# Two-layer decoder: gated recurrence, then rotary attention, each followed by feed-forward

A Trainium2 kernel in Tile, and a series of changes to it. Each change is traced through the code, then its result is given.

The kernel processes 1056 token columns in three blocks (`BL`) through a recurrent layer and an attention layer, each followed by a gated feed-forward part in `ffn`. Weights and activations are split into a high and a low float32r part, and `mm_fm` and `mm_tm` add three products per tile in PSUM on the tensor engine, while the vector and scalar engines evacuate, normalise and square, and GPSIMD adds up the squares. Output projections, norms and feed-forward tails are Python generators such as `outproj` and `postnorm`; `go`, `step` and the `plan` tables decide the order in which their instructions enter the program. Tiles share a few slots per tag (four `mm`, four `tmp`, three `acc`, two `xo` in pool `tp`, one `mixb`), and a slot returns once every access to its tile is done. Semaphores come from the recorded reads and writes, so what code order must ensure is that no tile waits for a slot whose holder needs that tile, or one queued behind it, to proceed.

## The inputs

The reference program's inputs, by name, type and shape:

~~~text
x_prompt: float32 [1, 1024, 1024]
x_sample: float32 [1, 32, 1024]
state_hgrn: float32 [1, 1, 8, 128, 128]
cache_k: float32 [1, 128, 4, 64]
cache_v: float32 [1, 128, 4, 64]
norm_mix_pre: float32 [2, 1024]
norm_mix_post: float32 [2, 1024]
norm_ffn_pre: float32 [2, 1024]
norm_ffn_post: float32 [2, 1024]
w_ffn_in: float32 [2, 1024, 5632]
w_ffn_out: float32 [2, 2816, 1024]
w_a_in: float32 [1, 1024, 4096]
a_lower_bound: float32 [2, 1024]
a_out_norm: float32 [1, 8, 128]
w_a_out: float32 [1, 1024, 1024]
kv_norm: float32 [1024]
w_kv: float32 [1024, 512]
w_b_q: float32 [1, 1024, 1024]
b_sinks: float32 [1, 16]
w_b_out: float32 [1, 1024, 1024]
~~~

## The kernel

This version passes the check below. Parts that the changes do not touch are left out, as marked.

~~~python
import numpy as np
from contextlib import ExitStack, nullcontext
import concourse.bass as bass
import concourse.bacc as bacc
import concourse.tile as tile
from concourse import bass_utils, mybir
F32 = mybir.dt.float32
F32R = mybir.dt.float32r
BF16 = mybir.dt.bfloat16
I32 = mybir.dt.int32
U8 = mybir.dt.uint8
AF = mybir.ActivationFunctionType
ALU = mybir.AluOpType
AX = mybir.AxisListType
PSUM = bass.MemoryType.PSUM
D = 1024
KT = 8
NP = 1024
NS = 32
NT = NP + NS
BL = [(0, 384), (384, 384), (768, 288)]
NB = 3
EPS = 1e-6
NF = 22
FBLK = [2, 4, 4, 4, 4, 4]
NEG = -1.0e38
PV = {n: 8 * i for i, n in enumerate(
    ["mix_pre0", "mix_post0", "ffn_pre0", "ffn_post0", "mix_pre1", "mix_post1", "ffn_pre1", "ffn_post1",
     "kv", "a_out", "lb0", "lb1"])}
def _masks():
    s = np.arange(128)[:, None]
    m = np.zeros((128, 704), np.float32)
    def level(group, unit, off, cols):
        w = 0
        for G in range(128 // group):
            for (b, delta) in cols:
                for i in range(unit):
                    t = G * group + b * unit + i
                    ok = (s // group == G) & ((s % group) // unit == b - delta)
                    m[:, off + w] = ok[:, 0]
                    w += 1
        return off + w
    o = level(4, 1, 0, [(0, 0), (1, 0), (2, 0), (3, 0), (1, 1), (2, 1), (3, 1), (2, 2), (3, 2), (3, 3)])
    rest = [(1, 1), (2, 1), (3, 1), (2, 2), (3, 2), (3, 3)]
    o = level(16, 4, o, rest)
    o = level(64, 16, o, rest)
    assert o == 704
    return m
def build(nc, tc, I, O):
    ctx = ExitStack()
    mult, add, sub, mn = ALU.mult, ALU.add, ALU.subtract, ALU.min
    cp = ctx.enter_context(tc.tile_pool(name="cp", bufs=1))
    xp = ctx.enter_context(tc.tile_pool(name="xp", bufs=1))
    tp = ctx.enter_context(tc.tile_pool(name="tp", bufs=1))
    pm = ctx.enter_context(tc.tile_pool(name="pm", bufs=4, space=PSUM))
    wp = ctx.enter_context(tc.tile_pool(name="wp", bufs=1))
    def pool(name, side="left"):
        p = tc.tile_pool(name=name, bufs=1, reuse_waits="tile", side=side)
        return p, p.__enter__()
    def close(p):
        p.__exit__(None, None, None)
    def tt(tag, bufs):
        return tp.tile([128, 384], F32, tag=tag, name=tag, bufs=bufs)
    def mmps():
        return pm.tile([128, 512], F32, tag="mm", name="mm")
    def tmp(bufs=4):
        return tp.tile([128, 384], F32, tag="tmp", name="tmp", bufs=bufs)
    ident = cp.tile([128, 128], F32, name="ident")
    nc.sync.dma_start(ident, I["ident"])
    pv = cp.tile([128, 96], F32, name="pv")
    nc.sync.dma_start(pv, I["pv"])
    ones = cp.tile([128, 128], F32, name="ones")
    nc.vector.memset(ones, 1.0)
    def pcol(name, k):
        c = PV[name] + k
        return pv[:, c:c + 1]
    def wunit(src, scale=None, lo=None):
        st = wp.tile([128, 1024], F32, tag="wst", name="wst", bufs=2)
        nc.sync.dma_start(st, src)
        wh = wp.tile([128, 1024], F32R, tag="wh", name="wh", bufs=4)
        wl = wp.tile([128, 1024], F32R, tag="wl", name="wl", bufs=4)
        if scale is not None:
            name, k0 = scale
            for k in range(4):
                s = slice(k * 256, k * 256 + 256)
                nc.scalar.activation(st[:, s], st[:, s], AF.Copy, scale=pcol(name, k0 + k))
        nc.scalar.copy(wh, st)
        (lo or nc.vector).tensor_tensor(wl, st, wh.bitcast(F32), sub)
        return wh, wl
    def wpair(arr, i, scale=None, lo=None):
        return [wunit(arr[2 * i + k], None if scale is None else (scale, 4 * k), lo) for k in range(2)]
    last_mm = [None]
    def mm_fm(ps, W, units, col, ah, al, nk=4, width=256, k_off=0):
        n = len(units) * nk * 3
        i = 0
        for u, (wh, wl) in enumerate(units):
            for k in range(nk):
                c = k * width + col
                h, l = wh[:, c:c + 128], wl[:, c:c + 128]
                a, b = ah(k_off + u * nk + k), al(k_off + u * nk + k)
                for (w, x) in ((h, a), (h, b), (l, a)):
                    last_mm[0] = nc.tensor.matmul(ps[:, :W], w, x, start=i == 0, stop=i == n - 1)
                    i += 1
    def mm_tm(ps, rows, units, xh, xl, t0):
        n = 24
        i = 0
        for u, (wh, wl) in enumerate(units):
            for k in range(4):
                h, l = wh[:, k * 256:k * 256 + 256], wl[:, k * 256:k * 256 + 256]
                kt = u * 4 + k
                a, b = xh[:, kt, t0:t0 + rows], xl[:, kt, t0:t0 + rows]
                for (x, w) in ((a, h), (b, h), (a, l)):
                    last_mm[0] = nc.tensor.matmul(ps[:rows, :256], x, w, start=i == 0, stop=i == n - 1)
                    i += 1
    def after_dense():
        return nullcontext() if last_mm[0] is None else tc.issue_after(last_mm[0].ins)
    def newton(dst, ss, n, cnt, wtag):
        v = tp.tile([128, n], F32, tag=wtag + "v", name="nv", bufs=2)
        t = tp.tile([128, n], F32, tag=wtag + "t", name="nt", bufs=2)
        nc.vector.tensor_scalar(v, ss, 1.0 / cnt, EPS, mult, add)
        nc.vector.tensor_scalar(dst.bitcast(I32), v.bitcast(I32), -0.5, float(0x5f3759df), mult, add)
        nc.vector.tensor_scalar(v, v, -0.5, None, mult)
        for _ in range(3):
            nc.vector.tensor_tensor(t, dst, dst, mult)
            nc.vector.tensor_tensor(t, t, v, mult)
            nc.vector.scalar_tensor_tensor(dst, t, 1.5, dst, add, mult)
    def newacc(b):
        acc = tt("acc", 3)
        if BL[b][1] < 384:
            nc.gpsimd.memset(acc[:, BL[b][1]:], 1.0)
        return acc
    def sq_acc(acc, W, src, first):
        if first:
            nc.scalar.activation(acc[:, :W], src, AF.Square)
        else:
            q = tmp()
            nc.scalar.activation(q[:, :W], src, AF.Square)
            nc.gpsimd.tensor_tensor(acc[:, :W], acc[:, :W], q[:, :W], add)
    def rstd(acc, r):
        ps = mmps()
        with after_dense():
            for j in range(3):
                nc.tensor.matmul(ps[:, j:j + 1], acc[:, j * 128:(j + 1) * 128], ones[:, 0:1], start=True, stop=True)
        newton(r, ps[:, 0:3], 3, D, "n3")
    def rbcast(dst, r, W):
        dm = tt("dm", 1).rearrange("p (a b) -> p a b", a=3)
        nc.vector.tensor_tensor(dm, ident.unsqueeze(1).broadcast_to([128, 3, 128]),
                                r.unsqueeze(2).broadcast_to([128, 3, 128]), mult)
        ps = mmps()
        with after_dense():
            nc.tensor.matmul(ps[:, :W], ones, dm.rearrange("p a b -> p (a b)")[:, :W], start=True, stop=True)
        nc.scalar.copy(dst[:, :W], ps[:, :W])
    def newx(b):
        W = BL[b][1]
        xh = xp.tile([128, KT, W], F32R, tag=f"xh{b}", name=f"xh{b}")
        xl = xp.tile([128, KT, W], F32R, tag=f"xl{b}", name=f"xl{b}")
        return xh, xl
    def put_x(b, k, src, xs, wname):
        W = BL[b][1]
        xh, xl = xs
        if wname is None:
            nc.scalar.copy(xh[:, k, :], src)
            nc.vector.tensor_tensor(xl[:, k, :], src, xh[:, k, :].bitcast(F32), sub)
        else:
            nc.scalar.activation(xh[:, k, :], src, AF.Copy, scale=pcol(wname, k))
            nc.vector.scalar_tensor_tensor(xl[:, k, :], src, pcol(wname, k), xh[:, k, :].bitcast(F32), mult, sub)
    def prenorm(b, acc):
        W = BL[b][1]
        r = cp.tile([128, 3], F32, tag=f"rt{b}", name=f"rt{b}")
        rstd(acc, r)
        rb = cp.tile([128, W], F32, tag=f"rb{b}", name=f"rb{b}")
        rbcast(rb, r, W)
        return r, rb
    def postnorm(b, mix, acc, w2, xold, wnext, spill, yout, done, more=None):
        W = BL[b][1]
        xos = []
        def load():
            k = len(xos)
            if k < KT:
                xo = tt("xo", 2) if more is None or k % 5 < 2 else more()
                nc.sync.dma_start(xo[:, :W], xold[:, k, :])
                xos.append(xo)
        for _ in range(2 if more is None else 5):
            load()
        r2 = tp.tile([128, 3], F32, tag="r2", name="r2", bufs=2)
        rstd(acc, r2)
        yield
        rb2 = tt("rb2", 1)
        rbcast(rb2, r2, W)
        yield
        if yout is None:
            xs = newx(b)
            nacc = newacc(b)
        dst = spill if yout is None else yout
        for k in range(KT):
            m = mix[:, k, :]
            nc.vector.scalar_tensor_tensor(m, m, pcol(w2, k), rb2[:, :W], mult, mult)
            nc.vector.tensor_tensor(m, m, xos[k][:, :W], add)
            load()
            if yout is None:
                put_x(b, k, m, xs, wnext)
                sq_acc(nacc, W, m, k == 0)
            if k % 2:
                nc.sync.dma_start(dst[:, k - 1:k + 1, :], mix[:, k - 1:k + 1, :])
        if yout is None:
            done(xs, None, None)
            yield
            r = cp.tile([128, 3], F32, tag=f"rt{b}", name=f"rt{b}")
            rstd(nacc, r)
            yield
            rb = cp.tile([128, W], F32, tag=f"rb{b}", name=f"rb{b}")
            rbcast(rb, r, W)
            done(xs, r, rb)
    def ffn(L, nx, post, wmix, w2, xold, wnext, spill, yout, res):
        gpc, gp = pool(f"fg{L}")
        gs = {}
        wu = {}
        def fin_mm(j, b):
            if j not in wu:
                wu[j] = wpair(I[f"wfi{L}"], j)
            if j not in gs:
                gs[j] = (gp.tile([128, NT], F32R, tag="gh", name="gh", bufs=5),
                         gp.tile([128, NT], F32R, tag="gl", name="gl", bufs=5))
            W = BL[b][1]
            xh, xl = nx[b][0]
            pa, pb = mmps(), mmps()
            mm_fm(pa, W, wu[j], 0, lambda k: xh[:, k, :], lambda k: xl[:, k, :])
            mm_fm(pb, W, wu[j], 128, lambda k: xh[:, k, :], lambda k: xl[:, k, :])
            return pa, pb
        def fin_ev(j, b, pa, pb):
            c0, W = BL[b]
            rb = nx[b][2]
            gh, gl = gs[j]
            ta, tb = tmp(), tmp()
            nc.vector.tensor_tensor(ta[:, :W], pa[:, :W], rb[:, :W], mult)
            nc.scalar.activation(ta[:, :W], ta[:, :W], AF.Silu)
            nc.vector.tensor_tensor(tb[:, :W], pb[:, :W], rb[:, :W], mult)
            nc.vector.tensor_tensor(tb[:, :W], tb[:, :W], ta[:, :W], mult)
            nc.scalar.copy(gh[:, c0:c0 + W], tb[:, :W])
            nc.vector.tensor_tensor(gl[:, c0:c0 + W], tb[:, :W], gh[:, c0:c0 + W].bitcast(F32), sub)
        def fin(j, b):
            fin_ev(j, b, *fin_mm(j, b))
        fin(0, 0)
        fin(0, 1)
        next(post)
        fin(1, 0)
        next(post)
        next(post)
        fin(1, 1)
        ps = fin_mm(0, 2)
        for _ in post:
            pass
        fin_ev(0, 2, *ps)
        fin(1, 2)
        close(wmix)
        mpc, mp = pool(f"fm{L}", "right")
        mix = mp.tile([128, KT, NT], F32, tag="mix", name="mix")
        last = len(FBLK) - 1
        accs, ts = {}, {}
        def fout(fi, blocks):
            f = FBLK[fi]
            w = 1024 // f
            base = sum(FBLK[:fi])
            for u in range(f):
                unit = wunit(I[f"wfo{L}"][base + u])
                for m in range(w // 128):
                    k = u * (w // 128) + m
                    for b in blocks:
                        c0, W = BL[b]
                        ps = mmps()
                        mm_fm(ps, W, [unit], m * 128, lambda q: gs[base + q][0][:, c0:c0 + W],
                              lambda q: gs[base + q][1][:, c0:c0 + W], nk=f, width=w)
                        dst = mix[:, k, c0:c0 + W]
                        if fi == 0:
                            nc.scalar.copy(dst, ps[:, :W])
                        else:
                            nc.vector.tensor_tensor(dst, dst, ps[:, :W], add)
                        if fi == last:
                            if k == 0:
                                accs[b] = newacc(b)
                            sq_acc(accs[b], W, dst, k == 0)
                if fi == last and u == 1 and blocks[0] > 0:
                    step(blocks[0] - 1)
        def step(b):
            if b not in ts:
                c0, W = BL[b]
                def done(*r):
                    res[b] = r
                ts[b] = postnorm(b, mix[:, :, c0:c0 + W], accs[b], w2, xold[b], wnext,
                                 None if spill is None else spill[b], None if yout is None else yout[b], done,
                                 lambda: mp.tile([128, 384], F32, tag="xo", name="xo", bufs=3))
            next(ts[b], None)
        j = 2
        for fi in range(1, last):
            for q in range(FBLK[fi]):
                for b in range(NB):
                    fin(j, b)
                if q == 0:
                    fout(fi - 1, range(NB))
                j += 1
        for b in range(NB):
            for q in range(FBLK[last]):
                wu.pop(j + q, None)
                fin(j + q, b)
                if b == 0 and q == 0:
                    fout(last - 1, range(NB))
                if b > 0 and q in (0, 1, 3):
                    step(b - 1)
                if b > 0 and q == 1:
                    step(b - 1)
            fout(last, [b])
        close(gpc)
        if yout is None:
            yield
        step(2)
        yield
        step(2)
        step(2)
        close(mpc)
        yield
        step(2)
        yield
        step(2)
    xs0d = [tc.dram_tile([128, KT, W], F32, name=f"xsa{b}") for b, (_, W) in enumerate(BL)]
    xs1d = [tc.dram_tile([128, KT, W], F32, name=f"xsb{b}") for b, (_, W) in enumerate(BL)]
    xs2d = [tc.dram_tile([128, KT, W], F32, name=f"xsc{b}") for b, (_, W) in enumerate(BL)]
    xin = [I[f"x{b}"] for b in range(NB)]
    V, KE = nc.vector, nc.gpsimd
    xs, rts, rbs = [None] * NB, [None] * NB, [None] * NB
    lb = cp.tile([128, 8], F32, name="lb")
    oml = cp.tile([128, 8], F32, name="oml")
    l0, l1 = pv[:, PV["lb0"]:PV["lb0"] + 8], pv[:, PV["lb1"]:PV["lb1"] + 8]
    mx = cp.tile([128, 8], F32, name="mx")
    e0 = cp.tile([128, 8], F32, name="e0")
    e1 = cp.tile([128, 8], F32, name="e1")
# ... lines 336 to 339 left out
    nc.scalar.activation(e1, e1, AF.Exp)
    V.tensor_tensor(e1, e0, e1, add)
    V.reciprocal(e1, e1)
    V.tensor_tensor(lb, e0, e1, mult)
    V.tensor_scalar(oml, lb, -1.0, 1.0, mult, add)
    mbc, mb = pool("mb0", "right")
    os = [None] * NB
    nx = [None] * NB
    def outproj(b, arr, pre, w2, xold, wnext, spill):
        W = BL[b][1]
        oh, ol = os[b]
        mix = mb.tile([128, KT, 384], F32, tag="mixb", name="mixb", bufs=1)
        acc = newacc(b)
        for k in range(KT):
            if k % 2 == 0:
                units = wpair(arr, k // 2, scale=pre)
            ps = mmps()
            mm_fm(ps, W, units, (k % 2) * 128, lambda q: oh[:, q, :], lambda q: ol[:, q, :])
            nc.scalar.copy(mix[:, k, :W], ps[:, :W])
            sq_acc(acc, W, mix[:, k, :W], k == 0)
            yield
        def done(*r):
            nx[b] = r
        yield from postnorm(b, mix[:, :, :W], acc, w2, xold[b], wnext, spill[b], None, done)
    def go(g, n=1):
        for _ in range(n):
            next(g, None)
    with tc.tile_pool(name="hp", bufs=1) as hp, \
            tc.tile_pool(name="hps", bufs=1, space=PSUM) as hps:
        def ht(tag, bufs=2):
            return hp.tile([128, 384], F32, tag=tag, name=tag, bufs=bufs)
        def xload(b, mid=None):
            W = BL[b][1]
            xs[b] = newx(b)
            acc = newacc(b)
            for k in range(KT):
                if k == 4 and mid is not None:
                    mid()
                xo = tt("xo", 2)
                nc.sync.dma_start(xo[:, :W], xin[b][:, k, :])
                put_x(b, k, xo[:, :W], xs[b], "mix_pre0")
                sq_acc(acc, W, xo[:, :W], k == 0)
            yield
            r = rts[b] = cp.tile([128, 3], F32, tag=f"rt{b}", name=f"rt{b}")
            rstd(acc, r)
            yield
            rb = rbs[b] = cp.tile([128, W], F32, tag=f"rb{b}", name=f"rb{b}")
            rbcast(rb, r, W)
        first_units = [wunit(I["wfq"][0])]
        xl0 = xload(0, lambda: first_units.append(wunit(I["wfq"][1])))
        next(xl0)
        msk = hp.tile([128, 704], U8, name="msk")
        for c in (0, 352):
            mf = tmp()
            nc.sync.dma_start(mf[:, :352], I["msk"][:, c:c + 352])
            nc.vector.tensor_copy(msk[:, c:c + 352], mf[:, :352])
        NAT = 6
        atp = [hp.tile([128, 128], F32, name=f"atp{i}") for i in range(NAT)]
        ats = hp.tile([32, 32], F32, name="ats")
# ... lines 399 to 402 left out
        state = [hp.tile([128, 128], F32, name=f"state{h}") for h in range(8)]
        def vproj(p, b):
            units = wpair(I["wi"], p, lo=None)
            W = BL[b][1]
            vt = vts[p, b] = hp.tile([128, 3, 256], F32, tag="vt", name="vt", bufs=2)
            for jl in range(3):
                rows = min(128, W - jl * 128)
                ps = mmps()
                mm_tm(ps, rows, units, xs[b][0], xs[b][1], jl * 128)
                nc.scalar.activation(vt[:rows, jl, :], ps[:rows, :256], AF.Copy, scale=rts[b][:rows, jl:jl + 1])
        def gproj(p, b):
            units = wpair(I["wg"], p, lo=None)
            W = BL[b][1]
            ro = hp.tile([128, 6], F32, tag="ro", name="ro", bufs=2)
            newton(ro, ssq[p, b], 6, 128, "n6")
            for jl in range(3):
# ... lines 419 to 421 left out
                sg = hp.tile([128, 256], F32, tag="sg", name="sg", bufs=2)
# ... lines 423 to 429 left out
        def stage_a(h, b):
            W = BL[b][1]
# ... lines 432 to 437 left out
            c["XX"] = XX = hp.tile([128, 96, 10], F32, tag="XX", name="XX", bufs=2)
# ... lines 439 to 461 left out
        def stage_b(c):
# ... lines 463 to 465 left out
            c["YY"] = YY = hp.tile([128, 24, 28], F32, tag="YY", name="YY", bufs=1)
            c["ZZ"] = ZZ = hp.tile([128, 6, 112], F32, tag="ZZ", name="ZZ", bufs=1)
            c["K4"], c["K16"], c["K64"], c["Q64"] = K4, K16, K64, Q64 = ht("K4"), ht("K16", 1), ht("K64"), ht("Q64")
            SF = hp.tile([128, 96, 2], F32, tag="SF", name="SF", bufs=1)
            D4 = hp.tile([128, 96], F32, tag="D4", name="D4", bufs=1)
            D16 = hp.tile([128, 24], F32, tag="D16", name="D16", bufs=1)
            c["D64"] = D64 = hp.tile([128, 6], F32, tag="D64", name="D64", bufs=2)
            def suffix(Dv, n):
                KE.tensor_tensor(SF[:, :n, 1], Dv[:, :, 2], Dv[:, :, 3], mult)
                KE.tensor_tensor(SF[:, :n, 0], Dv[:, :, 1], SF[:, :n, 1], mult)
            Fv = Ft[:, :Wp].rearrange("p (g i) -> p g i", i=4)
            X = XX[:, :W4]
# ... lines 478 to 480 left out
            Y = YY[:, :W16]
# ... lines 482 to 492 left out
            def level(n, u, Dt, src, q_out, k_in, k_out, D_out):
                Dv = Dt.rearrange("p (g i) -> p g i", i=4)
                V.tensor_tensor(src[:, :, 4 * u:6 * u].rearrange("p a (b i) -> p a b i", i=u),
                                src[:, :, 2 * u:4 * u].rearrange("p a (b i) -> p a b i", i=u),
                                Dv[:, :, 1:3].unsqueeze(3).broadcast_to([128, n, 2, u]), mult)
                o, s = q_out(0, src[:, :, 0:u])
                nc.scalar.copy(o, s)
                for bb, off in ((1, u), (2, 4 * u)):
                    o, s = q_out(bb, src[:, :, off:off + u])
                    d = q_out(bb, Dv[:, :, 0:1].broadcast_to([128, n, u]))[1]
                    V.tensor_tensor(o, s, d, mult)
                V.tensor_tensor(src[:, :, 6 * u:7 * u], src[:, :, 5 * u:6 * u],
                                Dv[:, :, 1:2].broadcast_to([128, n, u]), mult)
                o, s = q_out(3, src[:, :, 6 * u:7 * u])
                V.tensor_tensor(o, s, q_out(3, Dv[:, :, 0:1].broadcast_to([128, n, u]))[1], mult)
                suffix(Dv, n)
                ki = k_in.rearrange("p (a b i) -> p a b i", b=4, i=u)
                ko = k_out.rearrange("p (a b i) -> p a b i", b=4, i=u)
                KE.tensor_tensor(D_out, Dv[:, :, 0], SF[:, :n, 0], mult)
                nc.scalar.copy(ko[:, :, 3], ki[:, :, 3])
                KE.tensor_tensor(ko[:, :, 2], ki[:, :, 2], Dv[:, :, 3:4].broadcast_to([128, n, u]), mult)
                KE.tensor_tensor(ko[:, :, 0:2], ki[:, :, 0:2],
                                 SF[:, :n].unsqueeze(3).broadcast_to([128, n, 2, u]), mult)
            Z = ZZ[:, :G]
# ... lines 517 to 542 left out
        def stage_c(c):
# ... lines 544 to 547 left out
            for q in range(n):
                pa = hps.tile([128, 512], F32, tag="hsc", name="psA", bufs=2)
                pb = hps.tile([128, 512], F32, tag="hsc", name="psB", bufs=2)
# ... lines 551 to 562 left out
            if b == 2:
                pa = hps.tile([128, 512], F32, tag="hsc", name="psA", bufs=2)
# ... lines 565 to 569 left out
            c["D128"] = D128 = hp.tile([128, 3], F32, tag="D128", name="D128", bufs=2)
# ... lines 571 to 576 left out
        def stage_d(c):
# ... lines 578 to 581 left out
            oraw = o_raw[h, b] = hp.tile([128, 3, 128], F32, tag="oraw", name="oraw", bufs=9)
            if h % 2 == 0:
                ssq[h // 2, b] = hp.tile([128, 6], F32, tag="ssq", name="ssq", bufs=2)
# ... lines 585 to 588 left out
            if b == 2:
                chunks.append((2, 32, ats, c["D64"][:, 4:5]))
                S0 = hp.tile([128, 128], F32, tag="S", name="S", bufs=1)
                nc.sync.dma_start(S0, I["state"][h])
            pt = hps.tile([128, 512], F32, tag="hs", name="pt", bufs=1)
            kT = hp.tile([128, 3, 128], F32, tag="kT", name="kT", bufs=1)
            po = hps.tile([128, 512], F32, tag="po", name="po", bufs=1)
# ... lines 596 to 604 left out
            for (q, rows, _, dcol) in chunks:
                j = 3 * b + q
                S = S0 if j == 8 else state[h]
                pu = hps.tile([128, 512], F32, tag="hs", name="pu", bufs=1)
# ... lines 609 to 623 left out
            for (q, rows, _, _) in chunks:
                jk = hp.tile([128, 128], F32, tag="jk", name="jk", bufs=1)
                nc.scalar.activation(jk[:rows], oraw[:rows, q, :], AF.Square, accum_out=sso[:rows, q:q + 1])
        def oback(b):
            W = BL[b][1]
            oh, ol = os[b] = newx(b)
            for h in range(8):
                pt = hps.tile([128, 512], F32, tag="hsc", name="pgt", bufs=2)
                for jl in range(3):
                    rows = min(128, W - jl * 128)
                    nc.tensor.transpose(pt[:, jl * 128:jl * 128 + rows], o_raw[h, b][:rows, jl, :],
                                        ident[:rows, :rows])
                nc.scalar.copy(oh[:, h, :], pt[:, :W])
                V.tensor_tensor(ol[:, h, :], pt[:, :W], oh[:, h, :].bitcast(F32), sub)
        def op0(b):
            return outproj(b, I["wao"], "a_out", "mix_post0", xin, "ffn_pre0", xs0d)
        OP = [op0(b) for b in range(NB)]
# ... lines 641 to 688 left out
    def run(g):
        for _ in g or ():
            pass
# ... lines 692 to 696 left out
    xs, rts, rbs = [None] * NB, [None] * NB, [None] * NB
    def take(b):
        xs[b], rts[b], rbs[b] = res[b]
    def split_v(vf, rows, vt):
        vv = vf[:rows].rearrange("p (g d) -> p g d", g=4)
        nc.scalar.copy(vt[:rows, :, 0:64], vv)
        nc.vector.tensor_tensor(vt[:rows, :, 64:128], vv, vt[:rows, :, 0:64].bitcast(F32), sub)
        return vt
    def rope(b, units, res):
        W = BL[b][1]
# ... lines 707 to 712 left out
        if cosin[b] is None:
            yield
            c0 = BL[b][0]
            cosin[b] = [ap.tile([128, 384], F32, tag=t, name=t, bufs=1) for t in ("cosr", "sinr")]
# ... lines 717 to 720 left out
        a = ap.tile([128, 2, 384], F32, tag="ra", name="ra", bufs=1)
# ... lines 722 to 729 left out
    def kproj(b):
        c0, W = BL[b]
        r = []
        yield from rope(b, wpair(I["wk"], 0, scale="kv", lo=None), r)
        a = r[0]
        kd = kds[b] = tc.dram_tile([4, 2, 32, W], F32, name=f"kd{b}")
        for hf in range(2):
            nc.sync.dma_start(kd[:, hf], a[:, hf, :W])
        kb = kbs[b] = ap.tile([128, 4, 512], F32, tag="kb", name="kb", bufs=2)
        for du in range(2):
            rs = slice(du * 64, du * 64 + 64)
            if b > 0:
                nc.sync.dma_start(kb[rs, :, 0:128], kds[b - 1].rearrange("g hf r t -> (hf r) g t")[:, :, 256:384])
            nc.sync.dma_start(kb[rs, :, 128:128 + W], kd.rearrange("g hf r t -> (hf r) g t"))
        if b == 2:
            nc.sync.dma_start(O["kp"], a[:, :, 128:256])
            nc.sync.dma_start(O["ks"][:, :, 96:128], a[:, :, 256:288])
    def vproj1(b):
        W = BL[b][1]
        xh, xl = xs[b]
        units = wpair(I["wv"], 0, scale="kv", lo=None)
        for jl in range(3):
            rows = min(128, W - jl * 128)
            ps = mmps()
            mm_tm(ps, rows, units, xh, xl, jl * 128)
            yield
            vf = tmp()[:, :256]
            nc.scalar.activation(vf[:rows], ps[:rows, :256], AF.Copy, scale=rts[b][:rows, jl:jl + 1])
            j = 3 * b + jl
            if j == 7:
                nc.sync.dma_start(O["vp"], vf)
            if j == 8:
                nc.sync.dma_start(O["vs"][96:128, :], vf[:32])
            vts[j] = split_v(vf, rows, ap.tile([128, 4, 128], F32R, tag="vt", name="vt", bufs=6))
            if jl < 2:
                yield
    take(0)
    gk, gv = kproj(0), vproj1(0)
    go(gk)
    go(f0)
    go(gk, 2)
    go(gv)
    go(f0)
    go(gv)
    ap2c, ap2 = pool("ap2")
    mbc, mb = pool("mb1", "right")
    os = [None] * NB
    nx = [None] * NB
    with tc.tile_pool(name="aps", bufs=1, space=PSUM, reuse_waits="tile") as aps:
        nsink = ap2.tile([128, 16], F32, name="nsink")
        nc.sync.dma_start(nsink, I["sinks"])
        nc.vector.tensor_scalar(nsink, nsink, -1.0, None, mult)
        mkf = tmp()
        nc.sync.dma_start(mkf, I["mk"])
        mk = ap2.tile([128, 384], BF16, name="mk")
        nc.vector.tensor_copy(mk, mkf)
        kc = ap2.tile([128, 4, 128], F32, name="kc")
        nc.sync.dma_start(kc, I["ckd"])
        vcf = tmp()[:, :256]
        nc.sync.dma_start(vcf, I["cv"])
        vc = split_v(vcf, 128, ap2.tile([128, 4, 128], F32R, name="vc"))
        nc.sync.dma_start(O["ks"][:, :, 0:96], I["ckf"][:, :, 32:128])
        nc.sync.dma_start(O["vs"][0:96, :], I["cv"][32:128, :])
        qts = {}
        def qproj(b, g):
            W = BL[b][1]
            r = []
            yield from rope(b, wpair(I["wq"], g, scale="mix_pre1", lo=None), r)
            a = r[0]
            qd = tc.dram_tile([2, 2, 2, 32, W], F32, name=f"qd{b}_{g}")
            for hf in range(2):
                nc.sync.dma_start(qd[:, :, hf].rearrange("pi pr r t -> (pi pr) r t"), a[:, hf, :W])
            qt = ap2.tile([128, 2, W], F32, tag="qt", name="qt", bufs=4)
            nc.sync.dma_start(qt, qd.rearrange("pi pr hf r t -> (pr hf r) pi t"))
            qts[b, g] = qt
        def att_s(b, g, jl):
            j = 3 * b + jl
            samp = j == 8
            rows = 32 if samp else 128
            qs = slice(jl * 128, jl * 128 + rows)
            kb = kbs[b]
# ... lines 811 to 818 left out
            rm = ap2.tile([128, 4], F32, tag="rm", name="rm", bufs=2)
            pss = []
            for pr in range(2):
                ps = aps.tile([128, 512], F32, tag="sc", name="sc", bufs=2)
# ... lines 823 to 839 left out
            ng = ap2.tile([128, 4], F32, tag="ng", name="ng", bufs=2)
            es = ap2.tile([128, 4], F32, tag="es", name="es", bufs=2)
            rs = ap2.tile([128, 4], F32, tag="rs", name="rs", bufs=2)
# ... lines 843 to 845 left out
            P = ap2.tile([128, 4, 256], F32, tag="P", name="P", bufs=2)
# ... lines 847 to 855 left out
        def att_t(c):
            rows, P = c["rows"], c["P"]
            N = 4 * rows
            off = c["lo"]
            c["pt"] = []
            for (vt, n) in c["vals"]:
                ptp = aps.tile([128, 512], F32, tag="ptp", name="ptp", bufs=1)
# ... lines 863 to 866 left out
                pth = ap2.tile([128, 512], F32R, tag="pth", name="pth", bufs=2)
                ptl = ap2.tile([128, 512], F32R, tag="ptl", name="ptl", bufs=2)
                nc.scalar.copy(pth[:n, :N], ptp[:n, :N])
                nc.vector.tensor_tensor(ptl[:n, :N], ptp[:n, :N], pth[:n, :N].bitcast(F32), sub)
                c["pt"].append((pth, ptl))
        def att_v(c):
            rows, g, qs, vals = c["rows"], c["g"], c["qs"], c["vals"]
            N = 4 * rows
            oh, ol = os[c["b"]]
            pav = aps.tile([128, 512], F32, tag="pav", name="pav", bufs=1)
            for i, ((vt, n), (pth, ptl)) in enumerate(zip(vals, c["pt"])):
                nc.tensor.matmul(pav[:, :N], vt[:n, g, :], pth[:n, :N], start=i == 0, stop=False)
                nc.tensor.matmul(pav[:, :N], vt[:n, g, :], ptl[:n, :N], start=False, stop=i == len(vals) - 1)
            pw = pav[:, :N].rearrange("p (pi pr q) -> p pi pr q", pi=2, pr=2)
            ot = tmp()[:, :256].rearrange("p (a q) -> p a q", a=2)
            nc.scalar.copy(ot[0:64, :, :rows], pw[64:128, :, 0, :])
            nc.scalar.copy(ot[64:128, :, :rows], pw[0:64, :, 1, :])
            nc.vector.tensor_tensor(ot[0:64, :, :rows], ot[0:64, :, :rows], pw[0:64, :, 0, :], add)
            nc.vector.tensor_tensor(ot[64:128, :, :rows], ot[64:128, :, :rows], pw[64:128, :, 1, :], add)
            nc.scalar.copy(oh[:, 2 * g:2 * g + 2, qs], ot[:, :, :rows])
            nc.vector.tensor_tensor(ol[:, 2 * g:2 * g + 2, qs], ot[:, :, :rows],
                                    oh[:, 2 * g:2 * g + 2, qs].bitcast(F32), sub)
        def op1(b):
            return outproj(b, I["wbo"], None, "mix_post1", xs1d, "ffn_pre1", xs2d)
        go(gv, 4)
        gq = [qproj(0, g) for g in range(4)]
        for g in range(4):
            go(gq[g])
            if g in (1, 2):
                go(f0)
            go(gq[g])
        K, Vp, Q = {}, {}, {}
        for b in (1, 2):
            take(b)
            K[b], Vp[b] = kproj(b), vproj1(b)
            Q[b] = [qproj(b, g) for g in range(4)]
        OP = [op1(b) for b in range(NB)]
        plan = {0: {}, 1: {}, 2: {}}
        k, v, q = K[1], Vp[1], Q[1]
        plan[0] = {0: [(k, 1)], 1: [(k, 2)], 2: [(v, 2)], 3: [(v, 2)], 4: [(v, 2)], 5: [(q[0], 1)], 6: [(q[0], 1)],
                   7: [(q[1], 1)], 8: [(q[1], 1)], 9: [(q[2], 1)], 10: [(q[2], 1)], 11: [(q[3], 1)], 12: [(q[3], 1)]}
        k, v, q, o = K[2], Vp[2], Q[2], OP[0]
        plan[1] = {0: [(k, 1), (k, 2)], 1: [(o, 1)], 2: [(v, 4)], 3: [(v, 2), (o, 1)], 4: [(q[0], 1), (o, 1)],
                   5: [(q[0], 1), (o, 1)], 6: [(o, 1)], 7: [(q[1], 1), (o, 1)], 8: [(q[1], 1), (o, 1)],
                   9: [(q[2], 1), (o, 1)], 10: [(q[2], 1)], 11: [(o, 1), (q[3], 1)], 12: [(q[3], 1)]}
        p, o = OP[0], OP[1]
        plan[2] = {0: [(p, 2)], 1: [], 2: [(o, 1)], 3: [], 4: [(o, 1), (p, 1)], 5: [(p, 1)], 6: [(o, 1)],
                   7: [], 8: [(o, 1)], 9: [(o, 1)], 10: [(o, 1)], 11: [(o, 1)], 12: [(o, 1)]}
        for b in range(NB):
            os[b] = newx(b)
            prev = None
            for u in range(13):
                if prev is not None:
                    att_t(prev)
                c = att_s(b, u // 3, u % 3) if u < 12 else None
                for f, n in plan[b][u]:
                    go(f, n)
                if prev is not None:
                    att_v(prev)
                prev = c
        go(OP[1])
        post = OP[2]
        for i in range(8):
            go(post)
            if i in (0, 4, 6):
                go(OP[1], 2 if i == 0 else 1)
    close(ap2c)
    close(apc)
    run(ffn(1, nx, post, mbc, "ffn_post1", xs2d, None, None, [O[f"y{b}"] for b in range(NB)], [None] * NB))
    ctx.close()
def _units(w, groups):
    k, _ = w.shape
    out = []
    for cols in groups:
        sub = w[:, cols].reshape(k // 512, 4, 128, 256)
        out.append(sub.transpose(0, 2, 1, 3).reshape(k // 512, 128, 1024))
    return np.ascontiguousarray(np.concatenate(out, 0))
def _fout_units(w):
    out = []
    k = 0
    for f in FBLK:
        width = 1024 // f
        blk = w[k * 128:(k + f) * 128].reshape(f, 128, f, width)
        out.append(blk.transpose(2, 1, 0, 3).reshape(f, 128, 1024))
        k += f
    return np.ascontiguousarray(np.concatenate(out, 0))
def pack(inp):
    g = {k: np.asarray(v) for k, v in inp.items()}
    x = np.concatenate([g["x_prompt"][0], g["x_sample"][0]], 0)
    xt = x.T.reshape(KT, 128, NT).transpose(1, 0, 2)
    A = {f"x{b}": np.ascontiguousarray(xt[:, :, c0:c0 + W]) for b, (c0, W) in enumerate(BL)}
    r = np.arange
# ... lines 959 to 999 left out
    A["cos"] = np.ascontiguousarray(np.tile(np.cos(ang).astype(np.float32), (4, 1)))
    A["sin"] = np.ascontiguousarray(np.tile(np.sin(ang).astype(np.float32), (4, 1)))
    return A
OUTS = {**{f"y{b}": (128, KT, W) for b, (_, W) in enumerate(BL)},
        "st_p": (8, 128, 128), "st_s": (8, 128, 128), "kp": (128, 2, 128), "ks": (128, 2, 128),
        "vp": (128, 256), "vs": (128, 256)}
def unpack(R):
    y = np.concatenate([R[f"y{b}"] for b in range(NB)], 2).transpose(1, 0, 2).reshape(D, NT).T
    def kk(a):
        return np.ascontiguousarray(a.reshape(4, 32, 2, 128).transpose(3, 0, 2, 1).reshape(1, 128, 4, 64))
    return (np.ascontiguousarray(y[:NP])[None], np.ascontiguousarray(y[NP:])[None],
            R["st_p"][None, None], R["st_s"][None, None],
            kk(R["kp"]), R["vp"].reshape(1, 128, 4, 64), kk(R["ks"]), R["vs"].reshape(1, 128, 4, 64))
def kernel(**inputs):
    A = pack(inputs)
    nc = bacc.Bacc("TRN2", target_bir_lowering=False, num_devices=1)
    I = {k: nc.dram_tensor("in_" + k, v.shape, mybir.dt.from_np(v.dtype), kind="ExternalInput").ap()
         for k, v in A.items()}
    O = {k: nc.dram_tensor("out_" + k, s, F32, kind="ExternalOutput").ap() for k, s in OUTS.items()}
    with tile.TileContext(nc) as tc:
        build(nc, tc, I, O)
    r = bass_utils.run_bass_kernel_spmd(nc, [{"in_" + k: v for k, v in A.items()}], core_ids=[0])
    return unpack({k: r.results[0]["out_" + k] for k in OUTS})
~~~

## The check

Each version is built for the chip and then run in the instruction-level simulator with its race detector on. The run must end, and the outputs must be finite and agree with the reference within bounds. A version can fail by a data race (a PSUM bank conflict among them), a semaphore race, a deadlock, NaN or inf, wrong values, a read of memory that it has not written, or a refusal by the build. The simulator fills memory that was never written with NaN and refuses most reads of bytes that still belong to an earlier tile. Tile gives a tile its slot at its first write; tiles of one tag take their slots in the order in which the code first writes them, while other ready work may be reordered; a deadlock over slots is found when the kernel is built.

## Change 1, to the kernel above

~~~diff
--- before.py
+++ after.py
@@ -46,8 +46,9 @@
     o = level(64, 16, o, rest)
     assert o == 704
     return m
-def build(nc, tc, I, O):
+def build(nc, tc, I, O, dbg=None):
     ctx = ExitStack()
+    dbg = dbg or {}
     mult, add, sub, mn = ALU.mult, ALU.add, ALU.subtract, ALU.min
     cp = ctx.enter_context(tc.tile_pool(name="cp", bufs=1))
     xp = ctx.enter_context(tc.tile_pool(name="xp", bufs=1))
@@ -193,15 +194,15 @@
             nacc = newacc(b)
         dst = spill if yout is None else yout
         for k in range(KT):
-            m = mix[:, k, :]
-            nc.vector.scalar_tensor_tensor(m, m, pcol(w2, k), rb2[:, :W], mult, mult)
-            nc.vector.tensor_tensor(m, m, xos[k][:, :W], add)
-            load()
+            xo = tt("xo", 2)
+            nc.sync.dma_start(xo[:, :W], xold[:, k, :])
+            t = tmp()
+            nc.vector.scalar_tensor_tensor(t[:, :W], mix(k), pcol(w2, k), rb2[:, :W], mult, mult)
+            nc.vector.tensor_tensor(xo[:, :W], t[:, :W], xo[:, :W], add)
             if yout is None:
-                put_x(b, k, m, xs, wnext)
-                sq_acc(nacc, W, m, k == 0)
-            if k % 2:
-                nc.sync.dma_start(dst[:, k - 1:k + 1, :], mix[:, k - 1:k + 1, :])
+                put_x(b, k, xo[:, :W], xs, wnext)
+                sq_acc(nacc, W, xo[:, :W], k == 0)
+            nc.sync.dma_start(dst[:, k, :], xo[:, :W])
         if yout is None:
             done(xs, None, None)
             yield
@@ -286,9 +287,8 @@
                 c0, W = BL[b]
                 def done(*r):
                     res[b] = r
-                ts[b] = postnorm(b, mix[:, :, c0:c0 + W], accs[b], w2, xold[b], wnext,
-                                 None if spill is None else spill[b], None if yout is None else yout[b], done,
-                                 lambda: mp.tile([128, 384], F32, tag="xo", name="xo", bufs=3))
+                ts[b] = postnorm(b, lambda k: mix[:, k, c0:c0 + W], accs[b], w2, xold[b], wnext,
+                                 None if spill is None else spill[b], None if yout is None else yout[b], done)
             next(ts[b], None)
         j = 2
         for fi in range(1, last):
@@ -343,7 +343,7 @@
     V.tensor_tensor(lb, e0, e1, mult)
     V.tensor_scalar(oml, lb, -1.0, 1.0, mult, add)
     mbc, mb = pool("mb0", "right")
-    os = [None] * NB
+    omix, os = {}, [None] * NB
     nx = [None] * NB
     def outproj(b, arr, pre, w2, xold, wnext, spill):
         W = BL[b][1]
@@ -360,7 +360,7 @@
             yield
         def done(*r):
             nx[b] = r
-        yield from postnorm(b, mix[:, :, :W], acc, w2, xold[b], wnext, spill[b], None, done)
+        yield from postnorm(b, lambda k: mix[:, k, :W], acc, w2, xold[b], wnext, spill[b], None, done)
     def go(g, n=1):
         for _ in range(n):
             next(g, None)
@@ -773,7 +773,7 @@
     go(gv)
     ap2c, ap2 = pool("ap2")
     mbc, mb = pool("mb1", "right")
-    os = [None] * NB
+    omix, os = {}, [None] * NB
     nx = [None] * NB
     with tc.tile_pool(name="aps", bufs=1, space=PSUM, reuse_waits="tile") as aps:
         nsink = ap2.tile([128, 16], F32, name="nsink")
~~~

The change makes `postnorm` take `mix` as a callable, load each residual slice into an `xo` tile inside its loop, form and store the sum there, and keeps the opening `load()` calls. Two things are to be checked: whether the `xo` tiles written by `load()` give back their two slots to the loop's tiles, and whether every read of `mix` in `postnorm` precedes `close(mpc)`.

No call passes `more` any longer, so `for _ in range(2 if more is None else 5):` runs `load()` twice. Each call takes `tt("xo", 2)` and writes it with one DMA. The loop names neither `xos[k]` nor `load()`, so that DMA is the tile's only access and its release waits for nothing else. The loop then writes its own `xo` for k = 0 to 7. The add, `put_x`, `sq_acc` and the store that touch it belong to the same iteration, so for its slot iteration k + 2 waits at most for iteration k. Both early slots come back. The new `t` is read by the add of its own iteration, and in the closing loop `OP[1]` reaches this code after only k = 0 of `OP[2]`, whose square needs no `tmp`.

The only read of `mix` in `postnorm` is `mix(k)` in the `scalar_tensor_tensor` that writes `t`; the store reads `xo`. This loop stands after the second `yield`, so the third resumption traces it. For blocks 0 and 1, `step(b - 1)` is called once at q = 0 and twice at q = 1. For block 2, `step(2)` is called three times before `close(mpc)`. `c0` and `W` belong to one call of `step`, so each lambda keeps its own columns. Every read precedes the close.

Verdict: it passes the check.

Result: the version passed the check.

## Change 2, on top of change 1

This one passes the check and is taken as given; a later change starts from it.

~~~diff
--- before.py
+++ after.py
@@ -172,17 +172,8 @@
         rb = cp.tile([128, W], F32, tag=f"rb{b}", name=f"rb{b}")
         rbcast(rb, r, W)
         return r, rb
-    def postnorm(b, mix, acc, w2, xold, wnext, spill, yout, done, more=None):
+    def postnorm(b, mix, acc, w2, xold, wnext, spill, yout, done):
         W = BL[b][1]
-        xos = []
-        def load():
-            k = len(xos)
-            if k < KT:
-                xo = tt("xo", 2) if more is None or k % 5 < 2 else more()
-                nc.sync.dma_start(xo[:, :W], xold[:, k, :])
-                xos.append(xo)
-        for _ in range(2 if more is None else 5):
-            load()
         r2 = tp.tile([128, 3], F32, tag="r2", name="r2", bufs=2)
         rstd(acc, r2)
         yield
@@ -219,7 +210,6 @@
         def fin_mm(j, b):
             if j not in wu:
                 wu[j] = wpair(I[f"wfi{L}"], j)
-            if j not in gs:
                 gs[j] = (gp.tile([128, NT], F32R, tag="gh", name="gh", bufs=5),
                          gp.tile([128, NT], F32R, tag="gl", name="gl", bufs=5))
             W = BL[b][1]
@@ -256,14 +246,15 @@
         close(wmix)
         mpc, mp = pool(f"fm{L}", "right")
         mix = mp.tile([128, KT, NT], F32, tag="mix", name="mix")
-        last = len(FBLK) - 1
-        accs, ts = {}, {}
-        def fout(fi, blocks):
+        lu = {}
+        def fout(fi, blocks, accs=None, units=None):
             f = FBLK[fi]
             w = 1024 // f
             base = sum(FBLK[:fi])
-            for u in range(f):
-                unit = wunit(I[f"wfo{L}"][base + u])
+            for u in units or range(f):
+                if accs is None or u not in lu:
+                    lu[u] = wunit(I[f"wfo{L}"][base + u])
+                unit = lu[u]
                 for m in range(w // 128):
                     k = u * (w // 128) + m
                     for b in blocks:
@@ -276,39 +267,41 @@
                             nc.scalar.copy(dst, ps[:, :W])
                         else:
                             nc.vector.tensor_tensor(dst, dst, ps[:, :W], add)
-                        if fi == last:
+                        if accs is not None:
                             if k == 0:
                                 accs[b] = newacc(b)
                             sq_acc(accs[b], W, dst, k == 0)
-                if fi == last and u == 1 and blocks[0] > 0:
-                    step(blocks[0] - 1)
-        def step(b):
-            if b not in ts:
-                c0, W = BL[b]
-                def done(*r):
-                    res[b] = r
-                ts[b] = postnorm(b, lambda k: mix[:, k, c0:c0 + W], accs[b], w2, xold[b], wnext,
-                                 None if spill is None else spill[b], None if yout is None else yout[b], done)
-            next(ts[b], None)
         j = 2
-        for fi in range(1, last):
+        for fi in range(1, len(FBLK)):
+            lu.clear()
             for q in range(FBLK[fi]):
                 for b in range(NB):
                     fin(j, b)
                 if q == 0:
                     fout(fi - 1, range(NB))
                 j += 1
-        for b in range(NB):
-            for q in range(FBLK[last]):
-                wu.pop(j + q, None)
-                fin(j + q, b)
-                if b == 0 and q == 0:
-                    fout(last - 1, range(NB))
-                if b > 0 and q in (0, 1, 3):
-                    step(b - 1)
-                if b > 0 and q == 1:
-                    step(b - 1)
-            fout(last, [b])
+        accs = {}
+        lu.clear()
+        last = len(FBLK) - 1
+        def tail(b):
+            c0, W = BL[b]
+            def done(*r):
+                res[b] = r
+            return postnorm(b, lambda k: mix[:, k, c0:c0 + W], accs[b], w2, xold[b], wnext,
+                            None if spill is None else spill[b], None if yout is None else yout[b], done)
+        fout(last, [0], accs)
+        ts = {}
+        def step(b):
+            if b not in ts:
+                ts[b] = tail(b)
+            next(ts[b], None)
+        for b in (1, 2):
+            fout(last, [b], accs, [0])
+            step(b - 1)
+            fout(last, [b], accs, [1, 2])
+            step(b - 1)
+            step(b - 1)
+            fout(last, [b], accs, [3])
         close(gpc)
         if yout is None:
             yield
@@ -317,10 +310,11 @@
         step(2)
         step(2)
         close(mpc)
-        yield
-        step(2)
-        yield
-        step(2)
+        for b in (0, 1, 2):
+            yield
+            step(b)
+            yield
+            step(b)
     xs0d = [tc.dram_tile([128, KT, W], F32, name=f"xsa{b}") for b, (_, W) in enumerate(BL)]
     xs1d = [tc.dram_tile([128, KT, W], F32, name=f"xsb{b}") for b, (_, W) in enumerate(BL)]
     xs2d = [tc.dram_tile([128, KT, W], F32, name=f"xsc{b}") for b, (_, W) in enumerate(BL)]
@@ -767,9 +761,13 @@
     gk, gv = kproj(0), vproj1(0)
     go(gk)
     go(f0)
-    go(gk, 2)
+    go(gk)
+    go(f0)
+    go(f0)
     go(gv)
     go(f0)
+    take(0)
+    go(gk)
     go(gv)
     ap2c, ap2 = pool("ap2")
     mbc, mb = pool("mb1", "right")
@@ -892,9 +890,12 @@
         gq = [qproj(0, g) for g in range(4)]
         for g in range(4):
             go(gq[g])
-            if g in (1, 2):
+            if g < 2:
                 go(f0)
             go(gq[g])
+            if g < 2:
+                go(f0)
+        go(f0)
         K, Vp, Q = {}, {}, {}
         for b in (1, 2):
             take(b)
@@ -910,8 +911,8 @@
                    5: [(q[0], 1), (o, 1)], 6: [(o, 1)], 7: [(q[1], 1), (o, 1)], 8: [(q[1], 1), (o, 1)],
                    9: [(q[2], 1), (o, 1)], 10: [(q[2], 1)], 11: [(o, 1), (q[3], 1)], 12: [(q[3], 1)]}
         p, o = OP[0], OP[1]
-        plan[2] = {0: [(p, 2)], 1: [], 2: [(o, 1)], 3: [], 4: [(o, 1), (p, 1)], 5: [(p, 1)], 6: [(o, 1)],
-                   7: [], 8: [(o, 1)], 9: [(o, 1)], 10: [(o, 1)], 11: [(o, 1)], 12: [(o, 1)]}
+        plan[2] = {0: [(p, 2)], 1: [(o, 1)], 2: [(o, 1)], 3: [(o, 1)], 4: [(p, 1)], 5: [(o, 1), (p, 1)], 6: [(o, 1)],
+                   7: [(o, 1)], 8: [(o, 1)], 9: [(o, 1)], 10: [], 11: [(o, 1)], 12: [(o, 2)]}
         for b in range(NB):
             os[b] = newx(b)
             prev = None
@@ -924,12 +925,11 @@
                 if prev is not None:
                     att_v(prev)
                 prev = c
-        go(OP[1])
         post = OP[2]
         for i in range(8):
             go(post)
-            if i in (0, 4, 6):
-                go(OP[1], 2 if i == 0 else 1)
+            if i in (3, 7):
+                go(OP[1])
     close(ap2c)
     close(apc)
     run(ffn(1, nx, post, mbc, "ffn_post1", xs2d, None, None, [O[f"y{b}"] for b in range(NB)], [None] * NB))
~~~

## Change 3, on top of change 2

~~~diff
--- before.py
+++ after.py
@@ -126,7 +126,7 @@
             nc.vector.tensor_tensor(t, t, v, mult)
             nc.vector.scalar_tensor_tensor(dst, t, 1.5, dst, add, mult)
     def newacc(b):
-        acc = tt("acc", 3)
+        acc = tt("acc", 2)
         if BL[b][1] < 384:
             nc.gpsimd.memset(acc[:, BL[b][1]:], 1.0)
         return acc
~~~

The change lowers the slot count of the `acc` tag in `newacc` from three to two. Two things are to be checked: whether the `nacc` tiles awaiting their late `rstd` and the `accs` tiles of the `ffn` tail never need more than two slots, and whether `tmp` tiles in `sq_acc` can be released without waiting on an `acc` tile that itself waits on later `tmp` tiles.

The `ffn` tail calls `newacc` in this order: `accs[0]`, `accs[1]`, block 0's `nacc`, `accs[2]`, block 1's `nacc`, block 2's `nacc`. The first step of each `postnorm` frees its `accs` tile by `rstd(acc, r2)`, but `rstd(nacc, r)` of block 0 is traced only after `close(mpc)`. When the third `step(1)` needs its `nacc`, block 0's `nacc` and `accs[2]` hold both slots. `accs[2]` still lacks k = 6 and 7, which `fout(last, [b], accs, [3])` adds later.

In block 1's loop the square at k = 0 therefore cannot write `nacc`. For k = 1 to 4 the squares fill `q`, but each GPSIMD add into `acc` waits for that first write, so four `q` tiles hold all four `tmp` slots and `t` of k = 5 waits. The `q` tiles that `accs[2]` needs come behind it in code order, so `accs[2]` never reaches its `rstd` in `step(2)`. Block 0's `rstd` needs an `mm` tile first written after the one of that `rstd`. Neither `acc` slot returns: the circle is closed and the build deadlocks.

Verdict: it deadlocks.

Result: the version deadlocked.

~~~text
DeadlockException: Deadlock detected!
Tile acc_15714 (needed by I-15722, InstActivation from kernel.py::135) is waiting for a slot of tag 'acc' (without tag= or offset=, a tile's tag is its name) of pool 'tp' (bufs=2); all of that tag's slots are held by acc_15464, acc_15599.
Tile cosr_16731 (needed by I-16733, InstDMACopy from kernel.py::712) is waiting for a slot of tag 'cosr' (without tag= or offset=, a tile's tag is its name) of pool 'ap' (bufs=1); all of that tag's slots are held by cosr_16095.
Tile sinr_16732 (needed by I-16735, InstDMACopy from kernel.py::712) is waiting for a slot of tag 'sinr' (without tag= or offset=, a tile's tag is its name) of pool 'ap' (bufs=1); all of that tag's slots are held by sinr_16096.
[cut]
~~~

## Change 4, on top of change 1

~~~diff
--- before.py
+++ after.py
@@ -172,17 +172,8 @@
         rb = cp.tile([128, W], F32, tag=f"rb{b}", name=f"rb{b}")
         rbcast(rb, r, W)
         return r, rb
-    def postnorm(b, mix, acc, w2, xold, wnext, spill, yout, done, more=None):
+    def postnorm(b, mix, acc, w2, xold, wnext, spill, yout, done):
         W = BL[b][1]
-        xos = []
-        def load():
-            k = len(xos)
-            if k < KT:
-                xo = tt("xo", 2) if more is None or k % 5 < 2 else more()
-                nc.sync.dma_start(xo[:, :W], xold[:, k, :])
-                xos.append(xo)
-        for _ in range(2 if more is None else 5):
-            load()
         r2 = tp.tile([128, 3], F32, tag="r2", name="r2", bufs=2)
         rstd(acc, r2)
         yield
~~~

The change deletes the `load()` helper, the `xos` list, the opening loads and the `more` parameter from `postnorm`. Two things are to be checked: whether no remaining line or caller depends on `xos`, `load` or `more`, and whether each `xo` tile in the loop is loaded before it is read and keeps its slot until its store to `dst` has read it.

In the version it starts from, the loop of `postnorm` works on its own `xo`, on `t`, `mix(k)` and `rb2`; `xos`, `load` and `more` occur only in the deleted lines and the signature. The new signature has nine parameters, `b` to `done`. The call in `step` and the call in `outproj` each pass nine positional arguments, the last being `done`. Nothing is left that names a deleted object, and the two DMAs that disappear wrote tiles nobody read.

Each iteration writes `xo` by `nc.sync.dma_start(xo[:, :W], xold[:, k, :])`, then reads and overwrites it in `nc.vector.tensor_tensor(xo[:, :W], t[:, :W], xo[:, :W], add)`, a recorded dependency on the load. `put_x`, `sq_acc` and the store to `dst[:, k, :]` read the sum afterwards. The Trainium skill's DMA page gives only the completion semaphore as order between DMAs. The store counts among the accesses a release waits for, so the load of iteration k + 2 waits for the store of iteration k to complete. The loop contains no `yield`, so no other generator's `xo` falls between its eight tiles, and two slots suffice.

Verdict: it passes the check.

Result: the version passed the check.

## Change 5, on top of change 4

~~~diff
--- before.py
+++ after.py
@@ -915,12 +915,13 @@
                 if prev is not None:
                     att_v(prev)
                 prev = c
-        go(OP[1])
+        go(OP[1], 2)
         post = OP[2]
         for i in range(8):
             go(post)
-            if i in (0, 4, 6):
-                go(OP[1], 2 if i == 0 else 1)
+            if i in (0, 3, 7):
+                go(OP[1], 2 if i == 3 else 1)
+        go(OP[1])
     close(ap2c)
     close(apc)
     run(ffn(1, nx, post, mbc, "ffn_post1", xs2d, None, None, [O[f"y{b}"] for b in range(NB)], [None] * NB))
~~~

The change advances `OP[1]` twice before the closing `OP[2]` loop and moves its remaining steps to i of 0, 3 and 7 and after the loop. Two things are to be checked: whether the single `mixb` slot can pass from `OP[1]` to `OP[2]` without a circular wait, and whether `OP[1]` has set all of `nx[1]` before `ffn` reads it.

`plan[2]` advances `OP[1]` at u = 2, 4, 6, 8, 9, 10, 11 and 12, which is all eight `k` of `outproj`. `go(OP[1], 2)` then traces `rstd(acc, r2)` and `rbcast(rb2, r2, W)` before `OP[2]` begins. At i = 0, `go(post)` traces k = 0 of `OP[2]`: one `mm` tile, whose copy into `mix` waits for `mixb`. The next step of `OP[1]` is the `postnorm` loop, the last reader of its `mixb`. It needs no `mm` tile. `OP[2]` has asked for no `tmp` yet, because `sq_acc` at k = 0 squares straight into `acc`, so `t` and `q` queue behind nothing that waits. The `acc` of `OP[2]` comes before the `nacc` of `OP[1]` in code order, but block 2 is narrower than 384, so its first write is the `nc.gpsimd.memset` in `newacc`, which does not wait for `mixb`; the two take two of three slots. The loop ends and `mixb` passes on.

That was step 11 of 13. At i = 3 `go` runs twice: `rstd(nacc, r)`, then `rbcast` and `done(xs, r, rb)`, which sets all of `nx[1]`. The calls at i = 7 and after the loop meet an exhausted generator, and `next(g, None)` returns. `ffn` is called only afterwards, so it reads a complete `nx[1]`.

Verdict: it passes the check.

Result: the version passed the check.

## Change 6, on top of change 4

~~~diff
--- before.py
+++ after.py
@@ -902,7 +902,7 @@
                    9: [(q[2], 1), (o, 1)], 10: [(q[2], 1)], 11: [(o, 1), (q[3], 1)], 12: [(q[3], 1)]}
         p, o = OP[0], OP[1]
         plan[2] = {0: [(p, 2)], 1: [], 2: [(o, 1)], 3: [], 4: [(o, 1), (p, 1)], 5: [(p, 1)], 6: [(o, 1)],
-                   7: [], 8: [(o, 1)], 9: [(o, 1)], 10: [(o, 1)], 11: [(o, 1)], 12: [(o, 1)]}
+                   7: [], 8: [(o, 1)], 9: [], 10: [(o, 1)], 11: [], 12: [(o, 1)]}
         for b in range(NB):
             os[b] = newx(b)
             prev = None
@@ -915,12 +915,13 @@
                 if prev is not None:
                     att_v(prev)
                 prev = c
-        go(OP[1])
+        go(OP[1], 2)
         post = OP[2]
         for i in range(8):
             go(post)
-            if i in (0, 4, 6):
-                go(OP[1], 2 if i == 0 else 1)
+            if i in (0, 3, 7):
+                go(OP[1], 2 if i == 3 else 1)
+        go(OP[1])
     close(ap2c)
     close(apc)
     run(ffn(1, nx, post, mbc, "ffn_post1", xs2d, None, None, [O[f"y{b}"] for b in range(NB)], [None] * NB))
~~~

The change drops two `OP[1]` steps from `plan[2]` and respaces the rest around the closing `OP[2]` loop, at i of 0, 3 and 7. Two things are to be checked: whether `rbcast` in `OP[1]` can get an `mm` slot while `OP[2]` tiles await `mixb`, and whether the `tmp` tiles of both generators can be first written in code order without a circular wait.

`plan[2]` now advances `OP[1]` six times, and `go(OP[1], 2)` traces k = 6 and 7. In the closing loop, i = 0 traces k = 0 of `OP[2]` and then `rstd` of `OP[1]`; i = 1, 2 and 3 trace k = 1, 2 and 3 of `OP[2]`, and only then come `rbcast` and the `postnorm` loop of `OP[1]`. Each of those four `k` fills one `mm` tile whose reader is `nc.scalar.copy(mix[:, k, :W], ps[:, :W])`. That copy waits for the one `mixb` slot, held by `OP[1]` until its loop has read `mix(k)`. The loop needs `rb2`, `rb2` needs the `rbcast` matmul, and that matmul needs a fifth `mm` tile while all four slots are held. The circle is closed.

The `tmp` tag holds a second circle. The `q` tiles of `OP[2]` at k = 1 to 3 square its `mix` and precede every `t` of `OP[1]`'s loop in code order, yet they wait for `mixb`, which those `t` writes must free. The `mm` circle is met first because each `t` already waits for `rb2`. The build deadlocks.

Verdict: it deadlocks.

Result: the version deadlocked.

~~~text
DeadlockException: Deadlock detected!
Tile xo_20820 (needed by I-20821, InstDMACopy from kernel.py::189) is waiting for a slot of tag 'xo' (without tag= or offset=, a tile's tag is its name) of pool 'tp' (bufs=2); all of that tag's slots are held by xo_20800, xo_20809.
Tile mixb_20631 (needed by I-20671, InstTensorCopy from kernel.py::349) is waiting for a slot of tag 'mixb' (without tag= or offset=, a tile's tag is its name) of pool 'mb1' (bufs=1); all of that tag's slots are held by mixb_19744.
Tile mm_20794 (needed by I-20795, InstMatmult from kernel.py::152) is waiting for a slot of tag 'mm' (without tag= or offset=, a tile's tag is its name) of pool 'pm' (bufs=4); all of that tag's slots are held by mm_20646, mm_20692, mm_20733, mm_20762.
[cut]
~~~

## Change 7, on top of change 4

~~~diff
--- before.py
+++ after.py
@@ -902,7 +902,7 @@
                    9: [(q[2], 1), (o, 1)], 10: [(q[2], 1)], 11: [(o, 1), (q[3], 1)], 12: [(q[3], 1)]}
         p, o = OP[0], OP[1]
         plan[2] = {0: [(p, 2)], 1: [], 2: [(o, 1)], 3: [], 4: [(o, 1), (p, 1)], 5: [(p, 1)], 6: [(o, 1)],
-                   7: [], 8: [(o, 1)], 9: [(o, 1)], 10: [(o, 1)], 11: [(o, 1)], 12: [(o, 1)]}
+                   7: [], 8: [(o, 1)], 9: [], 10: [(o, 1)], 11: [], 12: [(o, 1)]}
         for b in range(NB):
             os[b] = newx(b)
             prev = None
@@ -915,12 +915,13 @@
                 if prev is not None:
                     att_v(prev)
                 prev = c
-        go(OP[1])
+        go(OP[1], 2)
         post = OP[2]
         for i in range(8):
             go(post)
-            if i in (0, 4, 6):
-                go(OP[1], 2 if i == 0 else 1)
+            if i in (0, 2, 6):
+                go(OP[1], 2 if i == 2 else 1)
+        go(OP[1])
     close(ap2c)
     close(apc)
     run(ffn(1, nx, post, mbc, "ffn_post1", xs2d, None, None, [O[f"y{b}"] for b in range(NB)], [None] * NB))
~~~

The change drops two `OP[1]` steps from `plan[2]` and respaces the rest around the closing `OP[2]` loop, at i of 0, 2 and 6. Two things are to be checked: whether the four `mm` slots suffice for `rbcast` in `OP[1]` while `OP[2]` awaits `mixb`, and whether the `tmp` tiles of `OP[2]`'s `sq_acc` and `OP[1]`'s `postnorm` can be first written in code order.

With six steps in `plan[2]` and `go(OP[1], 2)`, `OP[1]` has traced its eight `k` when the closing loop starts. At i = 0 come k = 0 of `OP[2]` and `rstd` of `OP[1]`, at i = 1 k = 1, at i = 2 k = 2, then `rbcast` and the `postnorm` loop of `OP[1]`. Three `mm` tiles of `OP[2]` are held, since their copies into `mix` wait for the single `mixb`. The tile of `rstd` is free again after `newton` has read it, so `rbcast` gets the fourth slot and `rb2` is written. This place holds.

The loop of `OP[1]` is the last reader of its `mixb`, and each read writes a `t = tmp()`. In code order the `q` tiles of `OP[2]` from `sq_acc` at k = 1 and k = 2 stand before the first `t`. Their squares read `OP[2]`'s `mix`, which has no slot until `OP[1]` gives up `mixb`. So `t` waits for `q`, `q` for `mixb`, and `mixb` for the reads that write `t`. The first two `xo` tiles stay loaded and unconsumed, so the third finds no slot. The build deadlocks.

Verdict: it deadlocks.

Result: the version deadlocked.

~~~text
DeadlockException: Deadlock detected!
Tile xo_20791 (needed by I-20792, InstDMACopy from kernel.py::189) is waiting for a slot of tag 'xo' (without tag= or offset=, a tile's tag is its name) of pool 'tp' (bufs=2); all of that tag's slots are held by xo_20771, xo_20780.
Tile mixb_20631 (needed by I-20671, InstTensorCopy from kernel.py::349) is waiting for a slot of tag 'mixb' (without tag= or offset=, a tile's tag is its name) of pool 'mb1' (bufs=1); all of that tag's slots are held by mixb_19744.
Tile mm_20898 (needed by I-20899, InstMatmult from kernel.py::103) is waiting for a slot of tag 'mm' (without tag= or offset=, a tile's tag is its name) of pool 'pm' (bufs=4); all of that tag's slots are held by mm_20646, mm_20692, mm_20733, mm_20857.
[cut]
~~~
